# A change to a kernel

A Trainium2 kernel in Tile. Each change is traced through the code before it is run; then its result is given, and at the end why.

## The inputs

From the reference program:

~~~python
D_MODEL = 1024
BATCH = 1
SEQ = 512
DEPTH = 1
D_MIX = D_MODEL
N_GROUPS = 4
GROUP_W = D_MIX // N_GROUPS
A_HEADS = 4
A_QK_DIM = GROUP_W // A_HEADS // 2
A_V_DIM = 2 * A_QK_DIM
B_HEADS = 4
B_HEAD_DIM = GROUP_W // B_HEADS
MOBA_BLOCK = 256
MOBA_TOPK = 3
C_HEADS = 4
C_V_DIM = GROUP_W // C_HEADS
C_K_DIM = C_V_DIM // 2
GLA_RANK = 16
GLA_TAU = 16.0
GLA_CHUNK = 64
D_WIDTH = GROUP_W
D_BLOCKS = 4
D_BLOCK_DIM = D_WIDTH // D_BLOCKS
CONV_W = 4
LRU_C = 8.0
N_EXPERTS = 32
TOP_K = 4
D_FF = D_MODEL
SWIGLU_ALPHA = 1.702
SWIGLU_LIMIT = 7.0
MOE_BLOCK = 128
Q_BLOCK = 128
EPS = 1e-6
A_Q = A_HEADS * 2 * A_QK_DIM
A_K = A_HEADS * 2 * A_QK_DIM
A_V = A_HEADS * A_V_DIM
B_Q = GROUP_W
B_K = GROUP_W
B_V = GROUP_W
C_Q = C_HEADS * C_K_DIM
C_K = C_HEADS * C_K_DIM
C_V = C_HEADS * C_V_DIM
C_G = GLA_RANK
C_R = C_HEADS * C_V_DIM
D_X = D_WIDTH
D_G = D_WIDTH
D_IN = A_Q + A_K + A_V + B_Q + B_K + B_V + C_Q + C_K + C_V + C_G + C_R + D_X + D_G
~~~

The reference program's inputs, by name, type and shape:

~~~text
x: float32 [1, 512, 1024]
c: float32 [1, 1024]
ada_w: float32 [1, 1024, 6144]
ada_b: float32 [1, 6144]
norm1_g: float32 [1, 1024]
norm2_g: float32 [1, 1024]
w_in: float32 [1, 1024, 2832]
w_out: float32 [1, 1024, 1024]
a_q_gain: float32 [1, 32]
a_k_gain: float32 [1, 32]
a_lam_q1: float32 [1, 32]
a_lam_k1: float32 [1, 32]
a_lam_q2: float32 [1, 32]
a_lam_k2: float32 [1, 32]
a_out_gain: float32 [1, 64]
b_q_gain: float32 [1, 64]
b_k_gain: float32 [1, 64]
c_w_g2: float32 [1, 16, 128]
c_b_g: float32 [1, 128]
c_out_gain: float32 [1, 64]
d_conv_w: float32 [1, 4, 256]
d_conv_b: float32 [1, 256]
d_w_a: float32 [1, 4, 64, 64]
d_b_a: float32 [1, 256]
d_w_x: float32 [1, 4, 64, 64]
d_b_x: float32 [1, 256]
d_lambda: float32 [1, 256]
router_w: float32 [1, 1024, 32]
router_b: float32 [1, 32]
exp_w_up: float32 [1, 32, 1024, 2048]
exp_b_up: float32 [1, 32, 2048]
exp_w_down: float32 [1, 32, 1024, 1024]
exp_b_down: float32 [1, 32, 1024]
~~~

## The kernel

This version passes the check below. Parts that the changes do not touch are left out, as marked.

~~~python
import contextlib
import numpy as np
import concourse.bacc as bacc
import concourse.bass as bass
import concourse.tile as tile
from concourse import mybir
from concourse.bass_utils import run_bass_kernel_spmd
F32 = mybir.dt.float32
F32R = mybir.dt.float32r
BF16 = mybir.dt.bfloat16
U32 = mybir.dt.uint32
I32 = mybir.dt.int32
AF = mybir.ActivationFunctionType
OP = mybir.AluOpType
AX = mybir.AxisListType
PSUM = bass.MemoryType.PSUM
S, D, E, FF = 512, 1024, 32, 1024
# ... lines 18 to 35 left out
def consts():
# ... lines 37 to 44 left out
    ii = i[None]
# ... lines 46 to 77 left out
def layout(inp):
    f = lambda n: np.asarray(inp[n])
    r = {}
    r["x"] = np.ascontiguousarray(f("x")[0].reshape(4, 128, D).transpose(1, 0, 2))
    ada = f("ada_w")[0].reshape(2, 4, 128, 6, 4, 2, 128)
    a1 = ada[:, :, :, 0:2].transpose(4, 0, 2, 1, 5, 3, 6).reshape(8, 128, 2048)
    a0 = ada[:, :, :, 0:2, 0].transpose(4, 2, 0, 1, 3, 5).reshape(2, 128, 2048)
    r["ada1"] = np.concatenate([a0, a1[2:]], 0)
    ada2 = f("ada_w")[0].reshape(8, 128, 6, 2, 512)[:, :, 2:6]
    r["ada2"] = np.ascontiguousarray(ada2.transpose(2, 3, 1, 0, 4).reshape(8, 128, 8, 512))
    r["adab2"] = np.ascontiguousarray(f("ada_b")[0][2048:].reshape(1, 4096))
    w_in = f("w_in")[0].reshape(8, 128, -1)
    for g, names in GROUPS:
        r["w" + g] = np.ascontiguousarray(w_in[:, :, group_cols(names)].transpose(1, 0, 2))
    r["wout"] = np.ascontiguousarray(f("w_out")[0].reshape(8, 128, D).transpose(1, 0, 2))
    r["rw"] = np.ascontiguousarray(f("router_w")[0].reshape(8, 128, E).transpose(1, 0, 2))
    r["wg2"] = np.ascontiguousarray(f("c_w_g2")[0])
    bd = np.zeros((128, 2, 2, 128), np.float32)
    for a, n in enumerate(("d_w_a", "d_w_x")):
# ... lines 97 to 101 left out
    pc = np.zeros((128, NPCOL), np.float32)
# ... lines 103 to 105 left out
    col = lambda v: np.asarray(v).reshape(-1, 128).T
# ... lines 107 to 110 left out
    for n, s in (("aqg", "a_q_gain"), ("akg", "a_k_gain"), ("bqg", "b_q_gain"), ("bkg", "b_k_gain"), ("aog", "a_out_gain"),
                 ("cog", "c_out_gain")):
        v = f(s)[0]
        put(n, np.tile(v, 128 // v.size)[:, None])
    put("cbg", col(f("c_b_g")[0]))
    cw = f("d_conv_w")[0]
    put("convw", cw.reshape(4, 2, 128).transpose(2, 1, 0).reshape(128, 8))
# ... lines 118 to 121 left out
    put("alam", np.broadcast_to(np.concatenate([f("a_lam_q1")[0], f("a_lam_q2")[0], f("a_lam_k1")[0], f("a_lam_k2")[0]]), (128, 128)))
# ... lines 123 to 125 left out
    put("rb", np.broadcast_to(f("router_b")[0], (128, 32)))
# ... lines 127 to 129 left out
class Arena:
    def __init__(self, pool, name, n, dt):
        self.tiles = [pool.tile([128, 4096], dt, name=f"{name}{i}") for i in range(n)]
        self.freed = [[0] * 8 for _ in range(n)]
# ... lines 134 to 138 left out
    def alloc(self, nslots, key=None, short=False):
        best = None
        for a, fr in enumerate(self.freed):
            if a >= self.own and not short:
                continue
            for s in range(0, 8 - nslots + 1):
# ... lines 145 to 148 left out
                while size < 8:
# ... lines 150 to 156 left out
        if best is None:
            raise MemoryError(f"arena full: {sum(f is None for fr in self.freed for f in fr)} slots used, want {nslots}; live {[(k, v[2]) for k, v in self.live.items()]}")
        _, a, s = best
# ... lines 160 to 162 left out
        self.live[key] = (a, s, nslots)
        self.peak = max(self.peak, sum(f is None for fr in self.freed for f in fr))
        return ap
    def free(self, key):
        a, s, n = self.live.pop(key)
        self.clock += 1
        for i in range(s, s + n):
            self.freed[a][i] = self.clock
def bc(ap, shape):
    return ap.broadcast_to(list(shape))
SHORT = {"acx", "diag", "xs", "junk", "xnT", "ada", "hk", "w1r", "xb", "bd", "cq", "ck", "xc", "rg", "ig", "th", "sgt", "la", "hh", "gT", "lz", "gg", "bb",
         "eb", "qi", "kU", "kUn", "Sst", "hr", "X", "F", "atd", "at", "atx", "cv", "lateC", "osq", "oC", "gr", "dg", "dgg", "aq", "ak"}
class Mem:
    def __init__(self, pool, nf, nr):
        self.F = Arena(pool, "af", nf, F32)
        self.R = Arena(pool, "ar", nr, F32R)
        self.where = {}
    def extend(self, pool, name, n, dt, stay=True):
        ar = self.R if dt == F32R else self.F
        ar.tiles += [pool.tile([128, 4096], dt, name=f"{name}{i}") for i in range(n)]
        ar.freed += [[0] * 8 for _ in range(n)]
# ... lines 184 to 187 left out
        assert all(f is not None for fr in ar.freed[-n:] for f in fr), "tiles in use"
        del ar.tiles[-n:], ar.freed[-n:]
        ar.own = min(ar.own, len(ar.tiles))
    def __call__(self, key, shape, dt=F32):
        n = int(np.prod(shape[1:]))
        ar = self.R if dt == F32R else self.F
        assert key not in self.where, key
        ap = ar.alloc((n + 511) // 512, key, key.rstrip("0123456789") in SHORT)[:, :n]
        self.where[key] = ar
        if len(shape) > 2:
            names = "abcd"[:len(shape) - 1]
            ap = ap.rearrange(f"p ({' '.join(names)}) -> p {' '.join(names)}", **dict(zip(names[:-1], shape[1:-1])))
        return ap
    def free(self, *keys):
# ... lines 202 to 224 stand in the diff
    def add(self, gen, start=0.0, speed=1.0):
        self.live.append([gen, start, speed, None])
    def done(self, name):
        self.flags[name] = self.cur[1]
    def run(self):
        while self.live:
            ready = [x for x in self.live if x[3] is None or x[3] in self.flags]
            assert ready, [x[3] for x in self.live]
            at = lambda x: max(x[1], self.flags.get(x[3], 0.0))
            x = self.cur = min(ready, key=at)
            x[1], x[3] = at(x), None
            try:
                r = next(x[0])
            except StopIteration:
# ... lines 239 to 245 left out
ET = mybir.EngineType
ORD = {ET.PE, ET.DVE, ET.Activation, ET.Pool}
MORD = ((0, 2, 1, 3), (2, 1, 0, 3), (3, 0, 2, 1), (0, 3, 2, 1), (2, 0, 1, 3), (0, 2, 3, 1))
PORD = (("BQ", "BK", "CRDG"), ("BQ", "CRDG", "BK"), ("CRDG", "BQ", "BK"))
SPEED = dict(gd=0.587, gc=2.041, projs=0.642, cd=0.596, a=0.724, b=0.157, mod0=7.028, mod2=0.281, out=0.162, route=1.95, first=1.4)
OPT = dict(pin=2, gx=10, old=1, po=1, hp=4, sp=5, am1=1, am2=0, pe=6, wt=4, m_g1=0, m_sc2=0, m_sh2=0, m_g2=1, mord=4, db=2, gw=0, rt=12.125, st=4.73)
def emit_pre(nc, tc, I, O, P, M, switch):
    dma = nc.sync.dma_start
    V, A, G, T = nc.vector, nc.scalar, nc.gpsimd, nc.tensor
    act = A.activation
    free = M.free
    M.F.oldest = bool(OPT["old"])
    TABLES = "natural_log_exp_and_others"
    gates = P.tile([128, 4, E], F32, name="gates")
    posm = P.tile([128, 4, E], F32, name="posm")
    counts = P.tile([128, E], F32, name="counts")
    cst = P.tile([128, NEARLY], F32, name="cst")
    ident, ones, iota = (cst[:, i * 128:(i + 1) * 128] for i in range(3))
    hm = cst[:, 384:388]
    res = dict(gates=gates, posm=posm, counts=counts, ident=ident, ones=ones, iota=iota)
    class Ring:
        def __init__(self, key, n, shape, dt=F32):
            self.b = [M(f"{key}{i}", shape, dt) for i in range(n)]
            self.keys = [f"{key}{i}" for i in range(n)]
# ... lines 270 to 273 left out
        def free(self):
            free(*self.keys)
    with tc.tile_pool(name="pre", bufs=1) as pool:
        def t(name, shape, dt=F32, bufs=None):
            return pool.tile(shape, dt, name=name, bufs=bufs)
        cnt = [0, 0]
        A.preload_act_table_set(TABLES)
        pcol = t("pcol", [128, NPCOL])
        dma(pcol, I["pcol"])
        pc = lambda n, i=None, k=1: pcol[:, PCOL[n][0]:PCOL[n][0] + PCOL[n][1]] if i is None else pcol[:, PCOL[n][0] + i:PCOL[n][0] + i + k]
        dma(cst, I["cst"][:, :NEARLY])
        xs = M("xs", [128, 4, D])
        adar = Ring("ada", 6, [128, 2048])
        for tt in range(4):
            dma(xs[:, tt], I["x"][:, tt])
        aws = [adar()]
        dma(aws[0], I["ada1"][0])
        cond = t("cond", [128, 8])
        ec = t("ec", [128, 8])
        act(ec, pc("c"), AF.Exp, scale=-1.0)
        V.tensor_scalar(ec, ec, 1.0, None, op0=OP.add)
# ... lines 295 to 297 left out
        G.memset(epsc, EPS)
        def rsq(out, in_, scale):
            act(out, in_, AF.Ln, scale=scale, bias=epsc)
            act(out, out, AF.Exp, scale=-0.5)
        def split(src, H, L, pool_eng=0):
            A.copy(H, src)
            (G if pool_eng else V).tensor_tensor(L, src, H.bitcast(F32), op=OP.subtract)
# ... lines 305 to 307 left out
        def qk_norm(bank, pt, blk, dim, gain, key):
            o, sq = M(key, [128, 512]), sqr()
# ... lines 310 to 316 left out
        with tc.tile_pool(name="pp", bufs=1, space=PSUM) as psp:
            ps = lambda tag="s": psp.tile([128, 512], F32, name="ps_" + tag, bufs={"acc": 4, "s": 3, "t": 1}[tag])
            ms = t("ms", [128, 4])
            rs = t("rs", [128, 4])
# ... lines 321 to 323 left out
            for tt in range(4):
                act(junk, xs[:, tt], AF.Square, accum_out=ms[:, tt:tt + 1])
                rsq(rs[:, tt:tt + 1], ms[:, tt:tt + 1], 1.0 / D)
                V.tensor_scalar(diag[:, tt], ident, rs[:, tt:tt + 1], None, op0=OP.mult)
            raws, scs = [], []
            def load_w(ks):
                for k in ks:
                    raws.append(wrr()[:, 0:768])
                    dma(raws[k], I["wG1"][:, k])
            acs = {}
            acr = Ring("acx", 5, [128, 512])
            def mod1(k2, q):
                if k2 > 3:
                    return
                if k2:
                    aws.append(adar())
                    dma(aws[-1], I["ada1"][2 * k2 + q])
                n, w = (4, 512) if k2 else (8, 256)
                if k2 == 0:
                    c = acr()
                    acs[k2] = acs.get(k2, []) + [(c[:, 0:256], c[:, 256:512])]
                elif q == 0:
                    acs[k2] = [(acr(),)]
                for i in range(n):
                    jc = i if k2 == 0 else 4 * q + i
                    a = aws[2 * k2 + q][:, i * w:(i + 1) * w]
                    ac = acs[k2][-1]
# ... lines 351 to 355 left out
            def mod1_end(k2, kks=(0, 1)):
                p = ps("t")
                for a in range(2 * kks[0], 2 * kks[-1] + 2):
                    pair = [x[:, a * 128:(a + 1) * 128] for x in acs[k2][0]] if k2 else [x[:, a % 2 * 128:(a % 2 + 1) * 128] for x in acs[k2][a // 2]]
                    for i, x in enumerate(pair):
                        T.matmul(p[:, a:a + 1], x, ones[:, 0:1], start=i == 0, stop=i == len(pair) - 1)
                for kk in kks:
                    k = 2 * k2 + kk
                    sc = t("sc", [128, 3], bufs=6)
# ... lines 365 to 377 left out
            def prepare(k):
                wH, wL = wHr()[:, 0:768], wLr()[:, 0:768]
                split(raws[k], wH, wL, 1)
                sc, hk = scs[k], hkr()
# ... lines 382 to 396 left out
            with tc.manual_schedule(engines=ORD):
# ... lines 398 to 410 left out
                banks = [ps("acc") for _ in range(4)] + [ps("s") for _ in range(2)]
                for k in range(8):
                    if k in (0, 2, 4):
                        load_w(((2,), (3, 4), (5, 6, 7))[k // 2])
                    wH, wL = prepare(k) if k else w01
# ... lines 416 to 470 left out
            def split_w(raw, n):
                wH, wL = wHr()[:, :n], wLr()[:, :n]
# ... lines 473 to 475 left out
            def proj_T(g, out):
                n = I["w" + g].shape[2]
                nt = n // 128
                banks = [ps("acc") for _ in range(nt)]
                kc, ko = 1024 // n, 512 // n
                for k0 in range(0, 8, kc):
                    rv = wrr().rearrange("p (k n) -> p k n", k=kc)
                    dma(rv, I["w" + g][:, k0:k0 + kc])
                    for k1 in range(0, kc, ko):
                        wH, wL = split_w(rv[:, k1:k1 + ko].rearrange("p k n -> p (k n)"), 512)
# ... lines 486 to 494 left out
            def proj_N(g, out):
                n = I["w" + g].shape[2]
                banks = [ps("acc") for _ in range(4)]
                kc = 1024 // n
                for k0 in range(0, 8, kc):
# ... lines 500 to 502 left out
                    for k1 in range(kn):
                        k = k0 + k1
                        wH, wL = split_w(rv[:, k1], n)
# ... lines 506 to 583 left out
            def gla():
# ... lines 585 to 620 left out
                def level(s):
                    X = M(f"X{s}", [128, 512])
# ... lines 623 to 682 left out
                for tt in range(4):
                    sl = slice(tt * 128, (tt + 1) * 128)
                    at = atr()
                    for X, mk, eng in ((X16, "m16", V), (X8, "m8", G)):
# ... lines 687 to 689 left out
                        pv = p.rearrange("p (h i) -> p h i", h=4)
# ... lines 691 to 794 left out
            def attn_b():
# ... lines 796 to 799 left out
                for j in range(4):
                    for tl in range(2):
# ... lines 802 to 807 left out
                        if j % 2:
                            s = slice(j * 128 - 128, j * 128 + 128)
                            H, L = y_tile(2 + tl) if j == 1 else (yH[2 + tl], yL[2 + tl])
# ... lines 811 to 816 left out
            cols = {n: P.tile([128, 8], F32, name="col_" + n) for n in ("sh2", "sc2")}
            rw2 = t("rw2", [128, 8, E])
            rbc = t("rbc", [128, E])
            def mod2():
                adar = Ring("adb", 2, [128, 2, 512])
                for v, nm in [((0, "g1"), (1, "sh2"), (2, "sc2"), (3, "g2"))[i] for i in MORD[OPT["mord"]]]:
                    if nm in cols:
                        dst = cols[nm]
                    else:
                        dst = rows[nm] = M("row_" + nm, [128, D])
                    for half in range(2):
# ... lines 828 to 831 left out
                        for q in range(4):
                            aw = adar()
                            dma(aw, I["ada2"][v * 2 + half, :, 2 * q:2 * q + 2])
                            for jc in range(2):
                                cs = cond[:, 2 * q + jc:2 * q + jc + 1]
# ... lines 837 to 906 left out
            sg = []
            def gate_d():
# ... lines 909 to 911 left out
                c0 = float(np.sqrt(2.0 / np.pi))
# ... lines 913 to 980 left out
            def wout(ks, pair, banks):
                for k in ks:
                    for hf, w in enumerate(wout_w(k)):
                        for i, tt in enumerate(pair):
                            wout_mm(k, tt, banks[2 * i + hf], w, first=k == 6)
                    yield 2.6
            def wout_last(ks, pair, banks):
                ws = [(k, hf, w) for k in ks for hf, w in enumerate(wout_w(k))]
                for i, tt in enumerate(pair):
                    for k, hf, w in ws:
                        wout_mm(k, tt, banks[2 * i + hf], w, last=k == ks[-1])
                    for hf in range(2):
                        hs = slice(hf * 512, (hf + 1) * 512)
                        V.tensor_tensor(acc[tt][:, hs], banks[2 * i + hf], acc[tt][:, hs], op=OP.add)
                    done(f"x{tt}")
                    yield OPT["st"]
            def out_proj():
                yield "g1"
                yield "yD"
                for tt in (0, 1):
                    acc[tt] = M(f"acc{tt}", [128, D])
                    dma(acc[tt], I["x"][:, tt])
                for rnd, pair in enumerate(((0, 1), (2, 3))):
                    banks = [ps("acc") for _ in range(4)]
                    yield from wout((6, 7), pair, banks)
                    yield "yC"
                    yield from wout((4, 5), pair, banks)
                    if rnd:
                        free(*[f"y{p}{i}" for p in "HL" for i in (4, 5, 6, 7)])
                        res["Pm"] = M("P", [128, 4, 256], F32R)
                    yield "yA"
                    yield from wout((0, 1), pair, banks)
                    yield f"yB{rnd}"
                    if rnd == 0:
                        switch()
                        h2["H"] = res["h2H"] = M("h2H", [128, 4, D], F32R)
                        h2["L"] = res["h2L"] = M("h2L", [128, 4, D], F32R)
                    yield from wout_last((2, 3), pair, banks)
                    if rnd == 0:
                        for tt in (2, 3):
                            acc[tt] = M(f"acc{tt}", [128, D])
                            dma(acc[tt], I["x"][:, tt])
                free("row_g1", *[f"y{p}{i}" for p in "HL" for i in (0, 1, 2, 3)])
                done("out")
            h2 = {}
            def route(tt):
                with tc.high_priority() if tt >= OPT["hp"] else contextlib.nullcontext():
                    a = acc[tt]
                    m2 = ms2[:, tt:tt + 1]
                    act(h2["H"][:, tt], a, AF.Square, accum_out=m2)
                    rsq(m2, m2, 1.0 / D)
                    hT = M("hT", [128, 8, 128])
                    for hf in range(2):
                        p = ps("s")
                        for k4 in range(4):
                            k = hf * 4 + k4
                            T.transpose(p[:, k4 * 128:(k4 + 1) * 128], a[:, k * 128:(k + 1) * 128], ident)
                        dst = hT[:, hf * 4:hf * 4 + 4].rearrange("p a b -> p (a b)")
                        if hf:
                            A.copy(dst, p)
                        else:
                            V.tensor_copy(dst, p)
                    pl = ps("t")
                    for k in range(8):
                        T.matmul(pl[:, 0:E], hT[:, k], rw2[:, k], start=k == 0, stop=k == 7)
                    V.scalar_tensor_tensor(lg[:, tt], pl[:, 0:E], m2, rbc, op0=OP.mult, op1=OP.add)
                    free("hT")
                    oh = t("oh", [128, E, 4], bufs=2)
# ... lines 1049 to 1051 left out
                    V.tensor_tensor(oh, bc(io.unsqueeze(2), (128, E, 4)), bc(ixf[:, tt, 0:4].unsqueeze(1), (128, E, 4)), op=OP.is_equal)
                    V.tensor_reduce(sel[:, tt], oh, axis=AX.X, op=OP.add)
                    V.tensor_copy(selb[:, tt], sel[:, tt])
                    place(tt)
                    act(h2["H"][:, tt], a, AF.Copy, scale=m2)
                    i = V.scalar_tensor_tensor(h2["L"][:, tt], a, m2, h2["H"][:, tt].bitcast(F32), op0=OP.mult, op1=OP.subtract)
                    if tt >= OPT["pin"]:
                        tc.keep_in_program_order(i)
                done(f"r{tt}")
                yield OPT["rt"]
                V.tensor_scalar(e4[:, tt], m8[:, tt, 0:4], m8[:, tt, 0:1], None, op0=OP.subtract)
# ... lines 1063 to 1065 left out
                V.tensor_tensor(oh, oh, bc(e4[:, tt].unsqueeze(1), (128, E, 4)), op=OP.mult)
                V.tensor_reduce(gates[:, tt], oh, axis=AX.X, op=OP.add)
                yield 2.0
            bdR = P.tile([96, D], F32R, name="bdR")
            def load_bdn():
                bdn = M("bdn", [128, D])[0:96]
                for r in (0, 32, 64):
                    dma(bdn[r:r + 32], I["bdn"])
                A.copy(bdR, bdn)
                V.tensor_tensor(bdR[64:96], bdn[64:96], bdR[64:96].bitcast(F32), op=OP.subtract)
                free("bdn")
            def down_bias(tt, bank):
                gT = P.tile([96, 128], F32R, name="gTd", bufs=1)
                p = bank()[0:96, 0:128]
                for r in (0, 32, 64):
                    T.matmul(p[r:r + 32], gates[:, tt], ident, start=True, stop=True)
                A.copy(gT, p)
                V.tensor_tensor(gT[32:64], p[32:64], gT[32:64].bitcast(F32), op=OP.subtract)
                for hf in range(2):
                    hs = slice(hf * 512, hf * 512 + 512)
# ... lines 1086 to 1089 left out
                    G.tensor_tensor(acc[tt][:, hs], acc[tt][:, hs], tmp, op=OP.add)
                    free("tmpd")
                dma(O[tt * 128:(tt + 1) * 128], acc[tt])
                if tt == 0:
                    dma(O[S:S + 128], acc[tt])
                free(f"acc{tt}")
            def place(tt):
                p = ps("t")[:, 0:E]
# ... lines 1098 to 1100 left out
                V.scalar_tensor_tensor(posm[:, tt], p, 1.0, sel[:, tt], op0=OP.add, op1=OP.mult)
                V.tensor_scalar(posm[:, tt], posm[:, tt], -1.0, None, op0=OP.add)
            def routes():
                for tt in range(4):
                    yield f"x{tt}"
                    yield "sc2"
                    yield "sh2"
                    yield from route(tt)
                    if tt == 1:
                        yield "g2"
                        if OPT["db"] == 0:
                            yield "out"
                        load_bdn()
                        for t2 in range(OPT["db"]):
                            down_bias(t2, lambda: ps("t"))
                            yield 3.0
                res["db"] = range(OPT["db"], 4)
                res["down_bias"] = down_bias
# ... lines 1119 to 1134 stand in the diff
            TK.add(gate_d(), 0.0, SP["gd"])
            TK.add(gate_c(), 0.0, SP["gc"])
            TK.add(attn_a(), 0.0, SP["a"])
            TK.add(attn_b(), 0.0, SP["b"])
            TK.add(mod2(), SP["mod0"], SP["mod2"])
            TK.add(out_proj(), 0.0, SP["out"])
            TK.add(routes(), 0.0, SP["route"])
            TK.add(first(), 0.0, SP["first"])
            TK.run()
            res["g2"] = rows["g2"]
            res["cols"] = cols
            pc_ = ps("t")[:, 0:E]
            for tt in range(4):
                T.matmul(pc_, oneb, selb[:, tt], start=tt == 0, stop=tt == 3)
            V.tensor_copy(counts, pc_)
            for r in (wHr, wLr, wrr, sqr):
# ... lines 1151 to 1187 stand in the diff
                for r in (0, 32):
                    dma(yb[i][r:r + 32], I["bup"][:, s])
# ... lines 1190 to 1197 stand in the diff
        M.F.oldest = True
        raw = [M(f"raw{i}", [128, 1024]) for i in range(13)]
        fifo = list(raw)
        NH, NL = 4, 3
# ... lines 1202 to 1293 stand in the diff
            xs = raw[0].rearrange("p (a b) -> p a b", a=8)
            for k in range(8):
                p = ps("m", 2)
                for i, (h, tt) in enumerate([(h, tt) for tt in range(4) for h in (h2H, h2L)]):
                    T.matmul(p[:, 0:128], h[:, tt, k * 128:(k + 1) * 128], Pf[:, tt], start=i == 0, stop=i == 7)
                V.tensor_scalar(xs[:, k], p[:, 0:128], cols["sc2"][:, k:k + 1], cols["sh2"][:, k:k + 1], op0=OP.mult, op1=OP.add)
            g_, idx = slots(lambda tt: Pf[:, tt], lambda tt: gxr[:, 4 * tt:4 * tt + 4])
            hT = raw[1].rearrange("p (a b) -> p a b", a=8)
            n = 0
            for hf in range(2):
                bias = raw[2]
                dma(bias, bc(I["bup"][bass.ds(e, 1), hf * 1024:hf * 1024 + 1024], (128, 1024)))
                bg, bl = ps("u", 4), ps("u", 4)
                for k in range(8):
                    w = raw[3 + n % 4]
                    n += 1
# ... lines 1310 to 1316 stand in the diff
                V.tensor_tensor(l, bl, bias[:, 512:1024], op=OP.add)
                V.tensor_scalar(l, l, 7.0, -7.0, op0=OP.min, op1=OP.max)
                V.scalar_tensor_tensor(l, l, 1.0, g, op0=OP.add, op1=OP.mult)
                V.tensor_tensor(l, l, sg, op=OP.mult)
                p = ps("m", 2)
                for i in range(4):
                    T.transpose(p[:, i * 128:(i + 1) * 128], l[:, i * 128:(i + 1) * 128], ident)
                V.tensor_copy(hT[:, hf * 4:hf * 4 + 4], p.rearrange("p (a b) -> p a b", a=4))
            banks = [ps("d", 2) for _ in range(2)]
            for f in range(8):
                w = raw[3 + n % 4]
                n += 1
                dma(w, I["wexp"][bass.ds(e, 1), 16 + f].rearrange("o p c -> (o p) c"))
                for j, b in enumerate(banks):
                    T.matmul(b, hT[:, f], w[:, j * 512:j * 512 + 512], start=f == 0, stop=f == 7)
# ... lines 1332 to 1388 stand in the diff
        right = [tc.tile_pool(name="x1", bufs=1, side="right")]
        def switch():
            M.shrink(2, F32)
            right[0].__exit__(None, None, None)
            right[0] = tc.tile_pool(name="x2", bufs=1, side="right")
            M.extend(right[0].__enter__(), "xb", 2, F32R)
        M.extend(P, "xg", 1, F32)
        with tc.tile_pool(name="x0", bufs=1) as X:
            M.extend(X, "xf", 1, F32)
            M.extend(right[0].__enter__(), "xa", 2, F32, stay=False)
            res = emit_pre(nc, tc, I, O, P, M, switch)
            M.shrink(1, F32)
        with tc.tile_pool(name="x3", bufs=1) as X:
            M.extend(X, "xr", 1, F32R)
            emit_moe(nc, tc, I, O, P, M, res)
        right[0].__exit__(None, None, None)
def kernel(**inputs):
    arrays = layout(inputs)
    arrays.update(moe_layout(inputs))
    nc = bacc.Bacc("TRN2", target_bir_lowering=False, num_devices=1)
    I = {n: nc.dram_tensor(n, a.shape, mybir.dt.from_np(a.dtype), kind="ExternalInput").ap() for n, a in arrays.items()}
    out = nc.dram_tensor("out", (S + 128, D), F32, kind="ExternalOutput").ap()
    with tile.TileContext(nc) as tc:
        build(nc, tc, I, out)
    r = run_bass_kernel_spmd(nc, [arrays], core_ids=[0])
    return np.ascontiguousarray(r.results[0]["out"][:S]).reshape(1, S, D)
~~~

## The check

Each version is built for the chip and then run in the instruction-level simulator with its race detector on. The run must end, and the outputs must be finite and agree with the reference within bounds. A version can fail by a data race, a semaphore race, a deadlock, NaN or inf, wrong values, a read of memory that it has not written, or a refusal by the build. The simulator fills memory that was never written with NaN and refuses most reads of bytes that still belong to an earlier tile. Tile gives a tile its slot at its first write; tiles of one tag take their slots in the order in which the code first writes them, while other ready work may be reordered; a deadlock over slots is found when the kernel is built.

## Change 1, to the kernel above

~~~diff
--- before.py
+++ after.py
@@ -202,23 +202,23 @@
         for k in keys:
             self.where.pop(k).free(k)
 def select(V, Pm, iota, posm, e, tt):
-    for q in range(2):
-        V.tensor_scalar(Pm[:, tt, q * 128:(q + 1) * 128], iota, posm[:, tt, e + q:e + q + 1], None, op0=OP.is_equal)
-def gather_mm(T, p, k2, h2H, h2L, Pm, tts):
+    for c, s, n in e:
+        V.tensor_scalar(Pm[:, tt, s:s + n], iota[:, 0:n], posm[:, tt, c:c + 1], None, op0=OP.is_equal)
+def gather_mm(T, p, k2, h2H, h2L, Pm, tts, n=256):
     for kk in range(2):
         k = 2 * k2 + kk
         for tt in tts:
             for h in (h2H, h2L):
-                T.matmul(p[:, kk * 256:(kk + 1) * 256], h[:, tt, k * 128:(k + 1) * 128], Pm[:, tt],
+                T.matmul(p[:, kk * 256:kk * 256 + n], h[:, tt, k * 128:(k + 1) * 128], Pm[:, tt, 0:n],
                          start=kk == 0 and tt == 0 and h is h2H, stop=kk == 1 and tt == 3 and h is h2L, skip_group_check=True)
-def gather_end(V, A, E, p, k2, xH, xL, xt, cols):
-    x = xt[k2 % 2]
+def gather_end(V, A, E, p, k2, xH, xL, xt, cols, n=256, split=slice(0, 256)):
     for kk in range(2):
         k = 2 * k2 + kk
-        A.activation(x[:, kk], p[:, kk * 256:(kk + 1) * 256], AF.Identity, scale=cols["sc2"][:, k:k + 1], bias=cols["sh2"][:, k:k + 1])
-    dst = slice(2 * k2, 2 * k2 + 2)
-    V.tensor_copy(xH[:, dst], x)
-    E.tensor_tensor(xL[:, dst], x, xH[:, dst].bitcast(F32), op=OP.subtract)
+        A.activation(xt[:, k, 0:n], p[:, kk * 256:kk * 256 + n], AF.Identity, scale=cols["sc2"][:, k:k + 1], bias=cols["sh2"][:, k:k + 1])
+    if split:
+        dst = slice(2 * k2, 2 * k2 + 2)
+        V.tensor_copy(xH[:, dst, split], xt[:, dst, split])
+        E.tensor_tensor(xL[:, dst, split], xt[:, dst, split], xH[:, dst, split].bitcast(F32), op=OP.subtract)
 class Tasks:
     def __init__(self):
         self.live, self.flags, self.cur = [], {}, None
@@ -1119,16 +1119,16 @@
             def first():
                 yield "out"
                 xH, xL = (res.setdefault(n, M(n, [128, 8, 256], F32R)) for n in ("xH", "xL"))
-                xt = res["xt"] = [M(f"xt{i}", [128, 2, 256]) for i in range(2)]
+                xt = res["xt"] = M("xt", [128, 8, 256])
                 banks = [ps("acc") for _ in range(4)]
                 for tt in range(4):
                     yield f"r{tt}"
-                    select(V, res["Pm"], iota, posm, 0, tt)
+                    select(V, res["Pm"], iota, posm, [(0, 0, 128)], tt)
                     for k2 in range(4):
-                        gather_mm(T, banks[k2], k2, res["h2H"], res["h2L"], res["Pm"], (tt,))
+                        gather_mm(T, banks[k2], k2, res["h2H"], res["h2L"], res["Pm"], (tt,), 128)
                     yield 1.0
                 for k2 in range(4):
-                    gather_end(V, A, G if OPT["gx"] >> k2 & 1 else V, banks[k2], k2, xH, xL, xt, cols)
+                    gather_end(V, A, G if OPT["gx"] >> k2 & 1 else V, banks[k2], k2, xH, xL, xt, cols, 128, slice(0, 128))
             SP = SPEED
             TK.add(projs(), 0.0, SP["projs"])
             TK.add(lru_gla(), 0.0, SP["cd"])
@@ -1151,37 +1151,78 @@
                 r.free()
             free("late")
     return res
-def moe_layout(inp, ne=E):
-    wu = np.asarray(inp["exp_w_up"])[0, :ne]
-    wd = np.asarray(inp["exp_w_down"])[0, :ne]
-    w = np.empty((ne, 24, 128, 1024), np.float32)
-    w[:, 0:16] = wu.reshape(ne, 8, 128, 2, 2, 512).transpose(0, 4, 1, 2, 3, 5).reshape(ne, 16, 128, 1024)
-    w[:, 16:24] = wd.reshape(ne, 8, 128, 1024)
+def moe_layout(inp):
+    wu = np.asarray(inp["exp_w_up"])[0]
+    wd = np.asarray(inp["exp_w_down"])[0]
+    w = np.empty((E, 24, 128, 1024), np.float32)
+    w[:, 0:16] = wu.reshape(E, 8, 128, 2, 2, 512).transpose(0, 4, 1, 2, 3, 5).reshape(E, 16, 128, 1024)
+    w[:, 16:24] = wd.reshape(E, 8, 128, 1024)
     bu = np.asarray(inp["exp_b_up"])[0].reshape(E, 2, 2, 512).transpose(0, 2, 1, 3).reshape(E, 2048)
     eye = np.eye(E, dtype=np.float32)
-    return {"wexp": w, "bup": np.ascontiguousarray(bu), "bdn": np.ascontiguousarray(np.asarray(inp["exp_b_down"])[0]),
-            "selc": np.concatenate([eye, eye], 0),
-            "tid": np.concatenate([np.arange(S, dtype=np.float32).reshape(4, 128).T, S + np.arange(128, dtype=np.float32)[:, None], np.zeros((128, 3), np.float32)], 1),
-            "iota4": np.ascontiguousarray(np.broadcast_to(np.arange(S, dtype=np.float32), (128, S)))}
-def emit_moe(nc, tc, I, O, P, M, res, ne=E):
+    tid = np.zeros((128, TCOL), np.float32)
+    tid[:, 0:4] = np.arange(S).reshape(4, 128).T
+    tid[:, 4] = S + np.arange(128)
+    tid[:, 5:5 + E] = E - 1 - np.arange(E)
+    tid[:, 5] += 1 << 20
+    tid[:64, 5 + E:5 + 2 * E] = np.concatenate([eye, eye], 0)
+    tid[:, 5 + 2 * E:5 + 3 * E] = np.where(np.arange(E) <= NW, 0, 64)
+    return {"wexp": w, "bup": np.ascontiguousarray(bu), "bdn": np.ascontiguousarray(np.asarray(inp["exp_b_down"])[0]), "tid": tid,
+            "iota5": np.ascontiguousarray(np.broadcast_to(np.arange(S + 128, dtype=np.float32), (128, S + 128)))}
+TCOL = 5 + 3 * E
+NW = 15
+JOBS = []
+_w, _p = [(128, (r,)) for r in range(NW + 1)], [(64, (r, r + 1)) for r in range(NW + 1, E, 2)]
+while _w or _p:
+    JOBS += _w[:2] + _p[:1]
+    _w, _p = _w[2:], _p[1:]
+def emit_moe(nc, tc, I, O, P, M, res):
     dma = nc.sync.dma_start
     V, A, G, T = nc.vector, nc.scalar, nc.gpsimd, nc.tensor
     act = A.activation
     gates, posm, ident, ones, iota = (res[n] for n in ("gates", "posm", "ident", "ones", "iota"))
     h2H, h2L, g2, cols = res["h2H"], res["h2L"], res["g2"], res["cols"]
+    counts = res["counts"]
     with tc.tile_pool(name="moe", bufs=1) as pool, tc.tile_pool(name="mps", bufs=1, space=PSUM, reuse_waits="tile") as psp:
         def t(name, shape, dt=F32, bufs=None):
             return pool.tile(shape, dt, name=name, bufs=bufs)
         ps = lambda tag, bufs: psp.tile([128, 512], F32, name="ps_" + tag, bufs=bufs)
         gx = t("gx", [128, 4, E, 4], F32R)
-        tid = t("tid", [128, 8])
+        tid = t("tid", [128, TCOL])
         dma(tid, I["tid"])
-        sel0 = t("sel0", [64, E])
-        dma(sel0, I["selc"])
-        selc = t("selc", [64, E], F32R)
-        V.tensor_copy(selc, sel0)
+        kadd, eye2, more = (tid[:, 5 + i * E:5 + (i + 1) * E] for i in range(3))
         bHL = M("bHL", [128, 2048], F32R)
         yb = [M(f"yb{i}", [128, D]) for i in range(2)]
+        selc = t("selc", [64, E], F32R)
+        perm = t("perm", [64, E])
+        ordi = t("ordi", [1, E], I32)
+        cnts = t("cnts", [1, E])
+        posr = t("posr", [128, 4, E])
+        gatr = t("gatr", [128, 4, E])
+        def sort():
+            key, kk, kc = t("key", [128, E]), t("kk", [64, 2, E]), t("kc", [64, 4])
+            V.scalar_tensor_tensor(key, counts, 32.0, kadd, op0=OP.mult, op1=OP.add)
+            V.tensor_tensor(kk[:, 0], key[0:64], eye2[0:64], op=OP.mult)
+            V.tensor_tensor(kk[:, 1], counts[0:64], eye2[0:64], op=OP.mult)
+            V.tensor_reduce(kc[:, 0:2], kk, axis=AX.X, op=OP.add)
+            V.tensor_scalar(kk[:, 0], key[0:64], kc[:, 0:1], None, op0=OP.is_gt)
+            V.tensor_reduce(kc[:, 2:3], kk[:, 0], axis=AX.X, op=OP.add)
+            V.tensor_scalar(perm, iota[0:64, 0:E], kc[:, 2:3], None, op0=OP.is_equal)
+            V.tensor_copy(selc, perm)
+            p = ps("m", 2)
+            T.matmul(p[0:1, 0:E], tid[0:E, 0:1], perm[0:E], start=True, stop=True)
+            T.matmul(p[0:1, E:2 * E], kc[0:E, 1:2], perm[0:E], start=False, stop=True, skip_group_check=True)
+            V.tensor_copy(ordi, p[0:1, 0:E])
+            V.tensor_copy(cnts, p[0:1, E:2 * E])
+        def by_rank(src, dst, T_):
+            T_ = T_[0:E].rearrange("e (a b) -> e a b", a=4)
+            p = ps("m", 2)
+            for tt in range(4):
+                T.matmul(p[0:E, tt * 128:(tt + 1) * 128], src[:, tt], ident, start=True, stop=True)
+            A.copy(T_.rearrange("e a b -> e (a b)"), p[0:E])
+            p = ps("m", 2)
+            for tt in range(4):
+                T.matmul(p[:, tt * E:(tt + 1) * E], T_[:, tt], perm[0:E], start=True, stop=True)
+            V.tensor_copy(dst.rearrange("p a e -> p (a e)"), p[:, 0:4 * E])
         def up_bias():
             for i in range(2):
                 s = slice(i * D, i * D + D)
@@ -1190,8 +1231,8 @@
                 A.copy(bHL[0:64, s], yb[i][0:64])
                 G.tensor_tensor(bHL[32:64, s], yb[i][32:64], bHL[32:64, s].bitcast(F32), op=OP.subtract)
         def fill_gx():
-            A.copy(gx[:, :, :, 0], gates)
-            V.tensor_tensor(gx[:, :, :, 1], gates, gx[:, :, :, 0].bitcast(F32), op=OP.subtract)
+            A.copy(gx[:, :, :, 0], gatr)
+            V.tensor_tensor(gx[:, :, :, 1], gatr, gx[:, :, :, 0].bitcast(F32), op=OP.subtract)
             for tt in range(4):
                 V.tensor_scalar(gx[:, tt, :, 2:4], gx[:, tt, :, 0:2].bitcast(F32), 0.0, tid[:, tt:tt + 1], op0=OP.mult, op1=OP.add)
                 V.tensor_scalar(gx[:, tt, :, 3:4], gx[:, tt, :, 0:1].bitcast(F32), 0.0, 1.0, op0=OP.mult, op1=OP.add)
@@ -1202,92 +1243,136 @@
         wH = [M(f"eH{i}", [128, 1024], F32R) for i in range(NH)]
         wL = [M(f"eL{i}", [128, 1024], F32R) for i in range(NL)]
         state = dict(n=0)
-        def weights(e, c):
+        number = {}
+        def load(r, c):
+            w = fifo.pop(0)
+            fifo.append(w)
+            if r == 0:
+                dma(w, I["wexp"][0, c])
+            else:
+                if r not in number:
+                    number[r] = nc.values_load(ordi[0:1, r:r + 1], engines=(ET.SP,), min_val=0, max_val=E - 1)
+                dma(w, I["wexp"][bass.ds(number[r], 1), c].rearrange("o p c -> (o p) c"))
+            return w
+        def weights(r, c):
             n = state["n"]
-            r, H, L = fifo.pop(0), wH[n % NH], wL[n % NL]
-            fifo.append(r)
-            dma(r, I["wexp"][e, c])
-            A.copy(H, r)
+            w, H, L = load(r, c), wH[n % NH], wL[n % NL]
+            A.copy(H, w)
             eng = G if n % 4 == 2 else V
-            eng.tensor_tensor(L, r, H.bitcast(F32), op=OP.subtract)
+            eng.tensor_tensor(L, w, H.bitcast(F32), op=OP.subtract)
             state["n"] += 1
             return H, L
         Pm, xt, xH, xL = (res[n] for n in ("Pm", "xt", "xH", "xL"))
         hTH = M("hTH", [128, 8, 128], F32R)
         hTL = M("hTL", [128, 8, 128], F32R)
-        gb = [M(f"gb{i}", [128, 512]) for i in range(2)]
-        sb = [M(f"sb{i}", [128, 512]) for i in range(2)]
-        lb = [M(f"lb{i}", [128, 512]) for i in range(2)]
-        def slots(P_of, gx_of):
+        hTF = M("hTF", [128, 8, 128])
+        gsb, lbb = M("gsb", [128, 2, 512]), M("lb", [128, 2, 512])
+        gb, sb = gsb[:, 0], gsb[:, 1]
+        lb = [lbb[:, i] for i in range(2)]
+        def slots(P_of, gx_of, nc_=1):
             p = ps("m", 2)
             for tt in range(4):
-                T.matmul(p[:, 0:4], P_of(tt), gx_of(tt), start=tt == 0, stop=tt == 3)
-            g, i, ii = t("gs", [128, 1], bufs=4), t("if", [128, 2], bufs=4), t("ii", [128, 1], I32, bufs=4)
-            V.tensor_reduce(g, p[:, 0:2], axis=AX.X, op=OP.add)
-            V.tensor_scalar(i[:, 0:1], p[:, 3:4], -1.0, 1.0, op0=OP.mult, op1=OP.add)
-            V.scalar_tensor_tensor(i[:, 1:2], i[:, 0:1], tid[:, 4:5], p[:, 2:3], op0=OP.mult, op1=OP.add)
-            V.tensor_copy(ii, i[:, 1:2])
+                T.matmul(p[:, 0:4 * nc_], P_of(tt), gx_of(tt), start=tt == 0, stop=tt == 3)
+            g, i, ii = t("gs", [128, 1], bufs=4), t("if", [128, 2], bufs=4), [t("ii", [128, 1], I32, bufs=6) for _ in range(nc_)]
+            n = 128 // nc_
+            for q in range(nc_):
+                s, o = slice(q * n, q * n + n), 4 * q
+                V.tensor_reduce(g[s], p[s, o:o + 2], axis=AX.X, op=OP.add)
+                V.tensor_scalar(i[s, 0:1], p[s, o + 3:o + 4], -1.0, 1.0, op0=OP.mult, op1=OP.add)
+                V.scalar_tensor_tensor(i[s, 1:2], i[s, 0:1], tid[s, 4:5], p[s, o + 2:o + 3], op0=OP.mult, op1=OP.add)
+                V.tensor_copy(ii[q][0:n], i[s, 1:2])
             return g, ii
         def add_rows(y, idx):
             G.indirect_dma_start(out=O, out_offset=bass.IndirectOffsetOnAxis(ap=idx, axis=0), in_=y, in_offset=None,
                                  compute_op=OP.add, bounds_check=S + 127, oob_is_err=True)
+        place_of = [0] + [(j + 1) % 2 for j in range(1, len(JOBS))]
         sl = {}
-        def slots2(e):
-            for q in range(2):
-                sl[e + q] = slots(lambda tt: Pm[:, tt, q * 128:(q + 1) * 128], lambda tt: gx[:, tt, e + q])
-        def gather(k2):
+        def slots_of(j):
+            n, rs = JOBS[j]
+            c = place_of[j] * 128
+            sl[j] = slots(lambda tt: Pm[:, tt, c:c + 128], lambda tt: gx[:, tt, rs[0]:rs[0] + len(rs)].rearrange("p r c -> p (r c)"), len(rs))
+        def select_of(js):
+            e = [(r, place_of[j] * 128 + q * JOBS[j][0], JOBS[j][0]) for j in js for q, r in enumerate(JOBS[j][1])]
+            for tt in range(4):
+                select(V, Pm, iota, posr, e, tt)
+        def gather(k2, js):
             p = ps("m", 2)
-            gather_mm(T, p, k2, h2H, h2L, Pm, range(4))
-            gather_end(V, A, V, p, k2, xH, xL, xt, cols)
-        def up(e, hf, after={}):
-            q = e % 2
-            cs = slice(q * 128, (q + 1) * 128)
+            gather_mm(T, p, k2, h2H, h2L, Pm, range(4), 128 * len(js))
+            wide = [place_of[j] * 128 for j in js if JOBS[j][0] == 128]
+            gather_end(V, A, V, p, k2, xH, xL, xt, cols, 128 * len(js), slice(wide[0], wide[-1] + 128) if wide else None)
+        def up(j, hf, after={}):
+            n, rs = JOBS[j]
+            c0 = place_of[j] * 128
+            cs = slice(c0, c0 + 128)
             bg, bl = ps("u", 4), ps("u", 4)
+            pair = ((bg, slice(0, 512)), (bl, slice(512, 1024)))
             for k in range(8):
-                H, L = weights(e, hf * 8 + k)
-                for b, s in ((bg, slice(0, 512)), (bl, slice(512, 1024))):
-                    T.matmul(b, xH[:, k, cs], H[:, s], start=k == 0, stop=False)
-                    T.matmul(b, xH[:, k, cs], L[:, s], start=False, stop=False)
-                    T.matmul(b, xL[:, k, cs], H[:, s], start=False, stop=False)
+                if n == 128:
+                    H, L = weights(rs[0], hf * 8 + k)
+                    for b, s in pair:
+                        T.matmul(b, xH[:, k, cs], H[:, s], start=k == 0, stop=False)
+                        T.matmul(b, xH[:, k, cs], L[:, s], start=False, stop=False)
+                        T.matmul(b, xL[:, k, cs], H[:, s], start=False, stop=False)
+                else:
+                    ws = [load(r, hf * 8 + k) for r in rs]
+                    for b, s in pair:
+                        for q, w in enumerate(ws):
+                            T.matmul(b[q * 64:q * 64 + 64], xt[:, k, c0 + q * 64:c0 + q * 64 + 64], w[:, s], start=k == 0, stop=False, skip_group_check=True)
                 for f in after.get(k, ()):
                     f()
-            sc = bc(selc[:, e:e + 1], (64, 128))
+            sc = bc(selc[:, rs[0]:rs[0] + 1], (64, 128))
+            if n < 128:
+                sc = t("sc", [64, 128], F32R, bufs=2)
+                V.tensor_copy(sc.rearrange("e (r s) -> e r s", s=n), bc(selc[:, rs[0]:rs[0] + len(rs)].bitcast(F32).unsqueeze(2), (64, len(rs), n)))
             for b, o in ((bg, 0), (bl, 512)):
-                T.matmul(b, sc, bHL[0:64, hf * 1024 + o:hf * 1024 + o + 512], start=False, stop=True)
-            g, sg, l = gb[hf], sb[hf], lb[hf]
+                T.matmul(b, sc, bHL[0:64, hf * 1024 + o:hf * 1024 + o + 512], start=False, stop=True, skip_group_check=True)
+            g, sg, l = gb, sb, lb[hf]
             V.tensor_scalar(g, bg, 7.0, None, op0=OP.min)
             act(sg, g, AF.Sigmoid, scale=1.702)
             V.tensor_scalar(l, bl, 7.0, -7.0, op0=OP.min, op1=OP.max)
             V.scalar_tensor_tensor(l, l, 1.0, g, op0=OP.add, op1=OP.mult)
             V.tensor_tensor(l, l, sg, op=OP.mult)
-        def tr(hf):
+        def tr(j, hf):
             p = ps("m", 2)
             for i in range(4):
                 T.transpose(p[:, i * 128:(i + 1) * 128], lb[hf][:, i * 128:(i + 1) * 128], ident)
             d = slice(hf * 4, hf * 4 + 4)
             pv = p.rearrange("p (a b) -> p a b", a=4)
-            A.copy(hTH[:, d], pv)
-            V.tensor_tensor(hTL[:, d], pv, hTH[:, d].bitcast(F32), op=OP.subtract)
-        def down(e, banks, fs):
+            if JOBS[j][0] == 128:
+                A.copy(hTH[:, d], pv)
+                V.tensor_tensor(hTL[:, d], pv, hTH[:, d].bitcast(F32), op=OP.subtract)
+            else:
+                A.copy(hTF[:, d], pv)
+        def down(j, banks, fs):
+            n, rs = JOBS[j]
             for f in fs:
-                H, L = weights(e, 16 + f)
-                for j, b in enumerate(banks):
-                    s = slice(j * 512, j * 512 + 512)
-                    T.matmul(b, hTH[:, f], H[:, s], start=f == 0, stop=False)
-                    T.matmul(b, hTH[:, f], L[:, s], start=False, stop=False)
-                    T.matmul(b, hTL[:, f], H[:, s], start=False, stop=f == 7)
-        def finish(e, banks):
-            y = yb[e % 2]
-            g, idx = sl.pop(e)
-            for j, b in enumerate(banks):
-                s = slice(j * 512, j * 512 + 512)
+                if n == 128:
+                    H, L = weights(rs[0], 16 + f)
+                    for i, b in enumerate(banks):
+                        s = slice(i * 512, i * 512 + 512)
+                        T.matmul(b, hTH[:, f], H[:, s], start=f == 0, stop=False)
+                        T.matmul(b, hTH[:, f], L[:, s], start=False, stop=False)
+                        T.matmul(b, hTL[:, f], H[:, s], start=False, stop=f == 7)
+                else:
+                    ws = [load(r, 16 + f) for r in rs]
+                    for i, b in enumerate(banks):
+                        s = slice(i * 512, i * 512 + 512)
+                        for q, w in enumerate(ws):
+                            T.matmul(b[q * 64:q * 64 + 64], hTF[:, f, q * 64:q * 64 + 64], w[:, s], start=f == 0, stop=f == 7, skip_group_check=True)
+        def finish(j, banks):
+            n, rs = JOBS[j]
+            y = yb[j % 2]
+            g, idx = sl.pop(j)
+            for i, b in enumerate(banks):
+                s = slice(i * 512, i * 512 + 512)
                 V.scalar_tensor_tensor(y[:, s], b, g, g2[:, s], op0=OP.mult, op1=OP.mult)
-            add_rows(y, idx)
-        def overflow(e, base):
-            dma(pgt, pgd[bass.ds(e, 1)].rearrange("o p c -> (o p) c"))
-            dma(gxt, gxd[bass.ds(e, 1)].rearrange("o p c -> (o p) c"))
+            for q in range(len(rs)):
+                add_rows(y[q * n:q * n + n], idx[q][0:n])
+        def overflow(r, e, base):
+            dma(pgt, pgd[bass.ds(r, 1)].rearrange("o p c -> (o p) c"))
+            dma(gxt, gxd[bass.ds(r, 1)].rearrange("o p c -> (o p) c"))
             V.tensor_copy(gxr, gxt)
-            dma(iot, I["iota4"][:, bass.ds(base, 128)])
+            dma(iot, I["iota5"][:, bass.ds(base, 128)])
             Pf = Pm[:, :, 0:128]
             for tt in range(4):
                 V.tensor_scalar(Pf[:, tt], iot, pgt[:, tt:tt + 1], None, op0=OP.is_equal)
@@ -1310,7 +1395,7 @@
                     dma(w, I["wexp"][bass.ds(e, 1), hf * 8 + k].rearrange("o p c -> (o p) c"))
                     for b, s in ((bg, slice(0, 512)), (bl, slice(512, 1024))):
                         T.matmul(b, xs[:, k], w[:, s], start=k == 0, stop=k == 7)
-                g, sg, l = gb[hf], sb[hf], lb[hf]
+                g, sg, l = gb, sb, lb[hf]
                 V.tensor_tensor(g, bg, bias[:, 0:512], op=OP.add)
                 V.tensor_scalar(g, g, 7.0, None, op0=OP.min)
                 act(sg, g, AF.Sigmoid, scale=1.702)
@@ -1332,57 +1417,63 @@
             for j, b in enumerate(banks):
                 s = slice(j * 512, j * 512 + 512)
                 V.scalar_tensor_tensor(yb[0][:, s], b, g_, g2[:, s], op0=OP.mult, op1=OP.mult)
-            add_rows(yb[0], idx)
+            add_rows(yb[0], idx[0])
         pgt = t("pgt", [128, 4])
         gxt = t("gxt", [128, 16])
         gxr = t("gxr", [128, 16], F32R)
         iot = t("iot", [128, 128])
         dbank = {}
-        for e in range(ne):
-            up(e, 0, {3: [lambda: tr(1)]} if e else {1: [up_bias]})
-            if e == 0:
+        last = len(JOBS) - 1
+        for j in range(last + 1):
+            up(j, 0, {3: [lambda: tr(j - 1, 1)]} if j else {1: [up_bias]})
+            if j == 0:
+                sort()
+                by_rank(posm, posr, lb[1])
+                by_rank(gates, gatr, gb)
                 fill_gx()
-                slots2(0)
+                slots_of(0)
                 for tt in res["db"]:
                     res["down_bias"](tt, lambda: ps("m", 2))
                 fifo += [M(f"raw{i}", [128, 1024]) for i in range(13, 16)]
-            if e:
-                down(e - 1, dbank[e - 1], range(4, 8))
-                finish(e - 1, dbank[e - 1])
-            after = {3: [lambda: tr(0)]}
-            if e % 2 and e + 1 < ne:
-                for tt in range(4):
-                    select(V, Pm, iota, posm, e + 1, tt)
+            if j:
+                down(j - 1, dbank[j - 1], range(4, 8))
+                finish(j - 1, dbank[j - 1])
+            after = {3: [lambda: tr(j, 0)]}
+            new = [i for i in (j + 1, j + 2) if i <= last] if j % 2 == 0 else []
+            if new:
+                select_of(new)
                 for k2 in range(4):
-                    after.setdefault(2 * k2 + 1, []).append(lambda k2=k2: gather(k2))
-            up(e, 1, after)
-            dbank[e] = [ps("d", 2) for _ in range(2)]
-            down(e, dbank[e], range(0, 4))
-            if e % 2 and e + 1 < ne:
-                slots2(e + 1)
-        tr(1)
-        down(ne - 1, dbank[ne - 1], range(4, 8))
-        finish(ne - 1, dbank[ne - 1])
+                    after.setdefault(2 * k2 + 1, []).append(lambda k2=k2: gather(k2, new))
+            up(j, 1, after)
+            dbank[j] = [ps("d", 2) for _ in range(2)]
+            down(j, dbank[j], range(0, 4))
+            for i in new:
+                slots_of(i)
+        tr(last, 1)
+        down(last, dbank[last], range(4, 8))
+        finish(last, dbank[last])
         cnt = t("cnt", [1, E + 1])
         cnti = t("cnti", [1, E + 1], I32)
-        V.tensor_copy(cnt[:, 0:E], res["counts"][0:1])
+        V.tensor_tensor(cnt[:, 0:E], cnts, more[0:1], op=OP.add)
         V.tensor_reduce(cnt[:, E:E + 1], cnt[:, 0:E], axis=AX.X, op=OP.max)
         V.tensor_copy(cnti, cnt)
         pgd = nc.dram_tensor("posm_scratch", [E, 128, 4], F32, kind="Internal").ap()
         gxd = nc.dram_tensor("gx_scratch", [E, 128, 16], F32, kind="Internal").ap()
+        M.free("xt")
         pg = M("pg", [128, 512])[:, 0:128].rearrange("p (e a) -> p e a", a=4)
         gxo = M("gxo", [128, 512]).rearrange("p (e a c) -> p e a c", a=4, c=4)
-        V.tensor_copy(pg, posm.rearrange("p a e -> p e a"))
         for tt in range(4):
+            V.tensor_tensor(pg[:, :, tt], posr[:, tt], more, op=OP.add)
             V.tensor_copy(gxo[:, :, tt], gx[:, tt].bitcast(F32))
         dma(pgd.rearrange("e p c -> p e c"), pg)
         dma(gxd.rearrange("e p c -> p e c"), gxo.rearrange("p e a c -> p e (a c)"))
-        most = nc.values_load(cnti[0:1, E:E + 1], min_val=0, max_val=S)
+        most = nc.values_load(cnti[0:1, E:E + 1], min_val=0, max_val=S + 64)
         with tc.If(most > 128):
-            with tc.For_i(0, ne, 1) as e:
-                ce = nc.values_load(cnti[0:1, bass.ds(e, 1)], min_val=0, max_val=S)
+            with tc.For_i(0, E, 1) as r:
+                ce = nc.values_load(cnti[0:1, bass.ds(r, 1)], min_val=0, max_val=S + 64)
+                e = nc.values_load(ordi[0:1, bass.ds(r, 1)], min_val=0, max_val=E - 1)
                 with tc.For_i(128, ce, 128) as base:
-                    overflow(e, base)
+                    overflow(r, e, base)
 def build(nc, tc, I, O):
     with tc.tile_pool(name="persist", bufs=1) as P:
         M = Mem(P, 5, 3)
~~~

### Trace

1. The diff, hunk by hunk.
 - `select` takes a list `(c, s, n)`. `gather_mm` and `gather_end` take a width `n`. `xt` is now one [128,8,256] arena block, and only `split` columns go into `xH`/`xL`.
 - `first()` selects and gathers 128 columns for expert 0, and its `xt` grows from 2 to 4 arena slots.
 - `moe_layout`: `tid` becomes [128,101], `iota4` becomes `iota5` (640 columns), and `selc` leaves the inputs. `JOBS` lists wide and paired jobs.
 - `emit_moe` head: the `sel0` load and the early `selc` copy go. New tiles there are `perm`, `ordi`, `cnts`, `posr`, `gatr`; new helpers are `sort` and `by_rank`. `fill_gx` reads `gatr`.
 - `load`/`weights`, `slots`, `up`, `tr`, `down`, `finish` work per job; `hTF`, `gsb`, `lbb` and tag `sc` are new.
 - The overflow body uses `r` for tables and `e` for weights.
 - The main loop runs over jobs and calls `sort` and `by_rank` at j = 0. The tail adds `more` and frees `xt`.

2. Job list and places. `_w` has 16 entries (ranks 0..15) and `_p` has 8 (16,18..30). Each round takes two wide and one pair, so there are 24 jobs: (0),(1),(16,17),(2),(3),(18,19).. with job 23 = (30,31). `place_of` is 0,0,1,0,1,.. At j=0 `new=[1,2]`, places 0 and 1; at j=2 `[3,4]`; at j=22 `[23]`, place 0, width 128. `wide` gives slice(0,128) for [1,2], slice(0,256) for [3,4], slice(128,256) for [5,6], None for [23]. Each is contiguous and correct.

3. Does a gather overwrite columns that job j still reads? `gather(k2)` is called after k = 2*k2+1 in `up(j, 1, after)` and writes rows 2*k2 and 2*k2+1 of `xt`, `xH`, `xL`. Those rows were consumed at k = 2*k2 and 2*k2+1 of the final half. Job 2 reads `xt[:, k, c0 + q * 64:...]` directly under the same order. Closed by `after.setdefault(2 * k2 + 1, [])`.

4. PSUM bits in `gather_mm` at n=128. The only start is kk=0, tt=0, h2H. It clears the bits of the whole bank, so kk=1 at columns 256..383 overwrites first and adds afterwards. That is the single `first_mm` idiom which the Trainium skill gives on its PSUM page. Paired outputs `b[0:64]` and `b[64:128]` each start at k=0 in different quadrants, so neither clears the other. Closed.

5. Arithmetic of `sort`. `key = counts*32 + 31 - e`, plus 2^20 for e=0, stays below 2^24 and is exact. Multiplying by the doubled eye and reducing leaves each partition's own key, and the count of greater keys is its rank, so expert 0 has rank 0. `perm[e, r]` is one-hot. `tid[0:E,0:1]` holds 0..31, so the first matmul yields expert numbers. The second has `start=False` at columns 32..63, whose bits the first cleared, and so overwrites. The values are right once `sort` has run.

6. `by_rank` transposes through ident into `lb[1]` or `gb`, partitions 0..31, then multiplies by `perm[0:E]`. At j=0, `lb[0]` holds the first half's result for `tr(0, 0)`, while `lb[1]` and `gb` have no later reader of old data. Closed.

7. Arena space, F32 in the mixture phase: 6 tiles, 48 slots. At the end: 16 raws = 32, `yb` 4, `xt` 4, `hTF` 2, `gsb` 2, `lb` 2, `row_g2` 2 = 48, exactly full. Before `raw13` comes: 42, plus acc2 and acc3 (4), plus `tmpd` 1 = 47. `M.free("xt")` precedes `pg` and `gxo`. It fits by count; the placement lines of `alloc` are left out, so contiguity is not settled. The PSUM tags m 2, u 4, d 2 still make 8 banks.

8. Overflow. A pair's position p becomes p+64 in `pg`, so p ≥ 64 falls at 128 and above; an unselected -1 becomes 63, below 128. `base` is at most 512, so `iota5` is read up to column 640, its width. Closed.

9. Who writes each new tile before its first read? `ordi` is read in `load` only for r > 0. Job 0 takes `dma(w, I["wexp"][0, c])`, so `ordi` is first read in job 1, after `sort()`. `posr` is first read in `select_of` at j=0, after `by_rank(posm, posr, lb[1])`. `gatr` is first read in `fill_gx`, after its `by_rank`. `cnts` is read in the tail. `hTF` is written in `tr` for a pair before `down` of that pair. These close.

10. Now `selc`. Before the change `V.tensor_copy(selc, sel0)` stood at the head, ahead of the loop. After it, the head has only `selc = t("selc", [64, E], F32R)`, and the sole write is `V.tensor_copy(selc, perm)` inside `sort()`. Is `sort()` called before the first reader?

11. The loop at j=0 begins `up(j, 0, {3: [lambda: tr(j - 1, 1)]} if j else {1: [up_bias]})`. Inside, n = 128 and rs = (0,). The k loop runs 0..7 with `up_bias` after k=1; `up_bias` writes `bHL`, not `selc`. Then comes `sc = bc(selc[:, rs[0]:rs[0] + 1], (64, 128))`, followed by `T.matmul(b, sc, bHL[0:64, hf * 1024 + o:...], start=False, stop=True, skip_group_check=True)` for both banks. Only after `up(0, 0)` returns does `if j == 0: sort()` run. The lines between the hunks of `emit_moe` (raws, `fifo`, `NH`, `NL`) do not call `sort`.

12. Could the dependency tracking move the write ahead of the read? The bias matmul is traced first, so a later copy into `selc` is at most a write after that read. The scheduler may reorder only ready work and cannot turn a later write into the producer. The matmul reads column 0 of a tile with no earlier writer, in every schedule. Had it reached the array, NaN weights would enter both u banks, but the unwritten read comes before that.

13. Remaining places. `slots` with nc_=2 reads rows 64..127 at columns 4..7 and moves them to `ii[1][0:64]`; `ii` has 6 buffers. `finish` scatters 64 rows for each pair member, with indices offset by `tid[s, 4:5]` for empty slots. The F32R `sc` tile is written by a copy before its matmul. No earlier failure appears in these.

14. Weighing. The missing producer of `selc` for job 0's first half is certain on every schedule and is met before any output forms. Tight space is only possible. NaN would be a consequence of the same read, later. The forecast is a read of a tile that was never written.

Verdict before the run: it reads memory that it has not written, or goes out of bounds (chance of passing: 4 in 100).

### Result

The version read memory that it had not written, or went out of bounds.

~~~text
RuntimeError: Attempt to read data for sbuf tensor selc_3054 (id: 125) accessed memory that's potentially conflicting with
  - caus_511 (line 278, 
~~~

## Why change 1 failed

Another version passed the same check. Against the failing version:

~~~diff
--- before.py
+++ after.py
@@ -1193,6 +1193,8 @@
         bHL = M("bHL", [128, 2048], F32R)
         yb = [M(f"yb{i}", [128, D]) for i in range(2)]
         selc = t("selc", [64, E], F32R)
+        sel0 = t("sel0", [64, 1], F32R)
+        V.tensor_copy(sel0, eye2[0:64, 0:1])
         perm = t("perm", [64, E])
         ordi = t("ordi", [1, E], I32)
         cnts = t("cnts", [1, E])
@@ -1306,6 +1308,16 @@
             cs = slice(c0, c0 + 128)
             bg, bl = ps("u", 4), ps("u", 4)
             pair = ((bg, slice(0, 512)), (bl, slice(512, 1024)))
+            if n == 128:
+                sc = bc(selc[:, rs[0]:rs[0] + 1] if j else sel0, (64, 128))
+            else:
+                sc = t("sc", [64, 128], F32R, bufs=2)
+                V.tensor_copy(sc.rearrange("e (r s) -> e r s", s=n), bc(selc[:, rs[0]:rs[0] + len(rs)].bitcast(F32).unsqueeze(2), (64, len(rs), n)))
+            def bias(first):
+                for b, s in pair:
+                    T.matmul(b, sc, bHL[0:64, hf * 1024 + s.start:hf * 1024 + s.stop], start=first, stop=True, skip_group_check=first)
+            if n < 128:
+                bias(True)
             for k in range(8):
                 if n == 128:
                     H, L = weights(rs[0], hf * 8 + k)
@@ -1317,15 +1329,11 @@
                     ws = [load(r, hf * 8 + k) for r in rs]
                     for b, s in pair:
                         for q, w in enumerate(ws):
-                            T.matmul(b[q * 64:q * 64 + 64], xt[:, k, c0 + q * 64:c0 + q * 64 + 64], w[:, s], start=k == 0, stop=False, skip_group_check=True)
+                            T.matmul(b[q * 64:q * 64 + 64], xt[:, k, c0 + q * 64:c0 + q * 64 + 64], w[:, s], start=False, stop=True, skip_group_check=True)
                 for f in after.get(k, ()):
                     f()
-            sc = bc(selc[:, rs[0]:rs[0] + 1], (64, 128))
-            if n < 128:
-                sc = t("sc", [64, 128], F32R, bufs=2)
-                V.tensor_copy(sc.rearrange("e (r s) -> e r s", s=n), bc(selc[:, rs[0]:rs[0] + len(rs)].bitcast(F32).unsqueeze(2), (64, len(rs), n)))
-            for b, o in ((bg, 0), (bl, 512)):
-                T.matmul(b, sc, bHL[0:64, hf * 1024 + o:hf * 1024 + o + 512], start=False, stop=True, skip_group_check=True)
+            if n == 128:
+                bias(False)
             g, sg, l = gb, sb, lb[hf]
             V.tensor_scalar(g, bg, 7.0, None, op0=OP.min)
             act(sg, g, AF.Sigmoid, scale=1.702)
~~~

The read is in `up(0, 0)`. After the k loop, `sc = bc(selc[:, rs[0]:rs[0] + 1], (64, 128))` becomes the stationary operand of the two bias matmuls. The change removed the early `V.tensor_copy(selc, sel0)`. The only write left is `V.tensor_copy(selc, perm)` in `sort()`, which the main loop calls after `up(0, 0)` returns. No producer precedes the read, so no schedule can supply one. `selc` was placed on bytes that had belonged to an earlier tile; the message names `caus_511` first, and its list is cut off. The message names no instruction, so the bias matmul is the likely reader; every other reader of `selc` is traced after `sort()`.

The deciding rule, that most reads of bytes still belonging to an earlier tile are refused, comes from the statement of the check, and the message reports such a read.

The repair writes `sel0` from `eye2[0:64, 0:1]` ahead of the loop, and job 0 uses it through `if j else sel0`. Rank 0 is expert 0, so this is the right selector: a cure. Issuing the pairs' bias first is not needed for this message.

A chip has no such check and would multiply `bHL` by leftover bytes, giving job 0's first half a wrong bias (not run).

The trace in hindsight. Steps 10 and 11 decided it: `selc` is written only in `sort()`, after `up(0, 0)`.

False: step 12, "NaN weights would enter both u banks", and step 14, "NaN would be a consequence of the same read". The message puts the bytes on memory of an earlier tile, `caus_511`, and the NaN fill covers only memory never written; NaN does not follow from this read.

The recounts hold: 24 jobs, 48 slots, `iota5` width 640, key below 2^24, 8 banks. The `tmpd` slot in step 7 rests on a left-out shape, and placement there was left open. The passing version keeps that arena demand, so the doubt about space is settled for the build. No second fault was named.

To carry over. When a change replaces a table loaded at the start by one computed inside the loop, find the call that computes it and compare its place with the first job's reads, including those made after an inner loop but before that call.
